# Two hybrid layers: delta-rule/HGRN mixing, MLP, convolution, PEER experts, final norm

A Trainium2 kernel in Tile, and a series of changes to it. Each change is traced through the code, then its result is given.

The kernel processes 256 tokens of width 1024 as two chunks of 128, whose residuals are `h[0]` and `h[1]`. Each chunk passes through `stage_in`, `stage_mix` (`gdn` and `hgrn`), `stage_mlp`, `stage_conv` and `stage_peer`; chunk 1 takes the state tiles `S1`, `S1h`, `halo`, `uhalo` and `xhalo` from chunk 0. TensorE does matmuls and transposes into PSUM, VectorE and ScalarE evacuate and compute, GpSimd gathers expert rows, and weights stream through the three-slot rings `w1` and `w2`. Tile derives every semaphore from the reads and writes, and a tile waits for a slot of its tag in its pool. SBUF pools are stacked on a left and a right side and are closed as stages end, so that later pools reuse their bytes.

## The inputs

The reference program's inputs, by name, type and shape:

~~~text
x: float32 [1, 256, 1024]
p: float32 [1, 1, 256, 256]
pre_mix_norm: float32 [1, 1024]
w_in: float32 [1, 1024, 4104]
gdn_conv: float32 [1, 4, 1536]
gdn_a_log: float32 [1, 4]
gdn_dt_bias: float32 [1, 4]
gdn_norm: float32 [1, 128]
hgrn_lb_logits: float32 [1, 512]
hgrn_norm: float32 [1, 128]
w_out: float32 [1, 1024, 1024]
post_mix_norm: float32 [1, 1024]
pre_mlp_norm: float32 [1, 1024]
w_mlp_up: float32 [1, 1024, 4096]
w_mlp_down: float32 [1, 4096, 1024]
post_mlp_norm: float32 [1, 1024]
w_ple_proj: float32 [1, 256, 1024]
ple_norm: float32 [1, 1024]
w_ple_gate: float32 [1, 1024, 1024]
meta_tokens_2: float32 [16, 1024]
norm_mix_g_2: float32 [1, 1024]
w_in_2: float32 [1, 1024, 2560]
sc_conv_w_2: float32 [1, 3, 512]
cf_conv_w_2: float32 [1, 31, 512]
cf_conv_b_2: float32 [1, 512]
cf_ln_g_2: float32 [1, 512]
cf_ln_b_2: float32 [1, 512]
out_norm_g_sc_2: float32 [1, 512]
out_norm_g_cf_2: float32 [1, 512]
w_out_2: float32 [1, 1024, 1024]
norm_ffn_g_2: float32 [1, 1024]
peer_w_q_2: float32 [1, 1024, 2048]
peer_sub_keys_2: float32 [1, 8, 2, 128, 128]
peer_u_2: float32 [1, 16384, 1024]
peer_v_2: float32 [1, 16384, 1024]
final_norm_g_2: float32 [1024]
~~~

## The kernel

This version passes the check below.

~~~python
from contextlib import ExitStack
import concourse.bass as bass
import concourse.tile as tile
from concourse import mybir
from concourse._compat import with_exitstack
import concourse._compat as _compat
def _warn_once_fixed(msg, *args, **kwargs):
    pass
_compat.warn_once_per_call_stack = _warn_once_fixed
_compat.log.warn_once_per_call_stack = _warn_once_fixed
FT = mybir.dt.float32
BF = mybir.dt.bfloat16
I32 = mybir.dt.int32
U32 = mybir.dt.uint32
AF = mybir.ActivationFunctionType
OP = mybir.AluOpType
AX = mybir.AxisListType
P = 128
T = 256
D = 1024
KT = D // P
EPS = 1e-6
NEG = -3.0e38
N_META = 16
TM = T + N_META
DBG = None
@with_exitstack
def body(ctx: ExitStack, tc: tile.TileContext, A, out):
    nc = tc.nc
    V, S, G, PE = nc.vector, nc.scalar, nc.gpsimd, nc.tensor
    def dbg(name, t, view=lambda o: o):
        if DBG is not None and name in DBG:
            nc.sync.dma_start(view(DBG[name]), t)
    def pool(name, bufs=1, side="left"):
        return tc.tile_pool(name=name, bufs=bufs, side=side, reuse_waits="tile")
    consts = ctx.enter_context(pool("consts"))
    resid = ctx.enter_context(pool("resid"))
    def psum(name, bufs, cx=ctx):
        return cx.enter_context(tc.tile_pool(name=name, bufs=bufs, space=bass.MemoryType.PSUM))
    class Stream:
        def __init__(self, name, pmm, ptp=None, small=None, scratch=None, ring=None, xp=None):
            self.pmm, self.ptp, self.small, self.scratch, self.ring, self.xp = pmm, ptp, small, scratch, ring, xp
            self.name = name
        def mm(self, shape=(P, 512)):
            return self.pmm.tile(list(shape), FT, name="mm" + self.name, tag="mm")
        def tp(self):
            if self.ptp is None:
                return self.mm((P, 4, P))
            return self.ptp.tile([P, 4, P], FT, name="tp" + self.name, tag="tp")
    def bc(ap, n):
        return bass.AP(tensor=ap.tensor, offset=ap.offset, ap=[[0, P], [1, n]])
    h = []
    for c in range(2):
        t = resid.tile([P, D], FT, name=f"h{c}")
        nc.sync.dma_start(t, A["x"][0, c * P:(c + 1) * P, :])
        h.append(t)
    w2p = ctx.enter_context(pool("w2", 3, "right"))
    w1ctx = ctx.enter_context(ExitStack())
    w1p = w1ctx.enter_context(pool("w1", 3, "right"))
    p0mm, p0tp, p1mm = psum("p0mm", 2), psum("p0tp", 1), psum("p1mm", 2)
    mixps = ctx.enter_context(ExitStack())
    pg, ph = psum("pg", 2, mixps), psum("ph", 1, mixps)
    def load_w(Z, w, c0, n, kt=KT, k0=0):
        t = Z.ring.tile([P, kt, n], FT, name="w", tag="w")
        nc.sync.dma_start(t, w.rearrange("(k p) n -> p k n", p=P)[:, k0:k0 + kt, c0:c0 + n])
        return t
    ident = consts.tile([P, P], FT, name="ident")
    upper = consts.tile([P, P], FT, name="upper")
    negm = consts.tile([P, P], FT, name="negm")
    lev = consts.tile([P, 8, P], FT, name="lev")
    ones = consts.tile([P, P], FT, name="ones")
    mhalf = consts.tile([P, 8], FT, name="mhalf")
    cols = [consts.tile([P, P], FT, name=f"cols{i}") for i in range(2)]
    iota16 = consts.tile([P, 16], FT, name="iota16")
    adt = consts.tile([P, 8], FT, name="adt")
    gnorm = consts.tile([P, P], FT, name="gnorm")
    hnorm = consts.tile([P, P], FT, name="hnorm")
    at = {}
    with ExitStack() as st:
        tp_ = st.enter_context(pool("init"))
        ji = tp_.tile([P, P], I32, name="ji")
        G.iota(ji, pattern=[[1, P]], base=0, channel_multiplier=-1)
        V.tensor_scalar(ident, ji, 0.0, None, op0=OP.is_equal)
        rowsrc = [("pre_mix_norm", 8), ("pre_mlp_norm", 8), ("norm_mix_g_2", 8), ("norm_ffn_g_2", 8),
                  ("gdn_conv", 48), ("sc_conv_w_2", 12), ("cf_conv_b_2", 4), ("cf_ln_g_2", 4), ("cf_ln_b_2", 4),
                  ("out_norm_g_sc_2", 4), ("out_norm_g_cf_2", 4), ("hgrn_lb_logits", 4)]
        rows = [tp_.tile([P, P], FT, name=f"rows{i}") for i in range(2)]
        V.memset(rows[0], 0.0)
        V.memset(rows[1], 0.0)
        r = 0
        for name, n in rowsrc:
            a = A[name]
            nc.scalar.dma_start(rows[0][r:r + n, :], bass.AP(tensor=a.tensor, offset=a.offset, ap=[[P, n], [1, P]]))
            at[name] = (0, r)
            r += n
        a = A["cf_conv_w_2"]
        nc.scalar.dma_start(rows[1][:124, :], bass.AP(tensor=a.tensor, offset=a.offset, ap=[[P, 124], [1, P]]))
        at["cf_conv_w_2"] = (1, 0)
        nc.scalar.dma_start(adt[:, 0:4], bc(A["gdn_a_log"], 4))
        nc.scalar.dma_start(adt[:, 4:8], bc(A["gdn_dt_bias"], 4))
        nc.scalar.dma_start(gnorm, bc(A["gdn_norm"], P))
        nc.scalar.dma_start(hnorm, bc(A["hgrn_norm"], P))
        for i in range(2):
            pt = p0tp.tile([P, 4, P], FT, name="ptc", tag="tp")[:, 0, :]
            PE.transpose(pt, rows[i], ident)
            V.tensor_copy(cols[i], pt)
        V.tensor_scalar(upper, ji, 0.0, None, op0=OP.is_ge)
        V.tensor_scalar(negm, upper, 1.0, 1.0e30, op0=OP.subtract, op1=OP.mult)
        strict = tp_.tile([P, P], FT, name="strict")
        V.tensor_scalar(strict, ji, 0.0, None, op0=OP.is_gt)
        ii = tp_.tile([P, P], I32, name="ii")
        jj = tp_.tile([P, P], I32, name="jj")
        G.iota(ii, pattern=[[1, P]], base=0, channel_multiplier=0)
        G.iota(jj, pattern=[[0, P]], base=0, channel_multiplier=1)
        xj = tp_.tile([P, P], I32, name="xj")
        V.tensor_tensor(xj, ii, jj, op=OP.bitwise_xor)
        xf = tp_.tile([P, P], FT, name="xf")
        V.tensor_tensor(xf, xj, strict, op=OP.mult)
        for l in range(8):
            V.tensor_scalar(lev[:, l, :], xf, float(2 ** l) - 0.5, None, op0=OP.is_ge)
        for l in range(7):
            V.tensor_sub(lev[:, l, :], lev[:, l, :], lev[:, l + 1, :])
        V.memset(ones, 1.0)
        V.memset(mhalf, -0.5)
        G.iota(iota16, pattern=[[1, 16]], base=0, channel_multiplier=0, allow_small_or_imprecise_dtypes=True)
    def col(name, i, n=1):
        b, r0 = at[name]
        return cols[b][:, r0 + i:r0 + i + n]
    pr = ctx.enter_context(pool("peer"))
    carry = ctx.enter_context(pool("carry"))
    st = []
    for c in range(2):
        st.append(Stream(str(c), (p0mm, p1mm)[c], (p0tp, None)[c],
                         small=ctx.enter_context(pool(f"small{c}", 2)),
                         scratch=ctx.enter_context(pool(f"scratch{c}", 2 - c)),
                         ring=(w1p, w2p)[c], xp=ctx.enter_context(pool(f"xT{c}", 2 - c))))
    ain = ctx.enter_context(pool("ain", 2))
    aout1 = ctx.enter_context(pool("aout1"))
    mixctx = ctx.enter_context(ExitStack())
    Zg = Stream("g", pg, small=mixctx.enter_context(pool("smallg", 2)))
    Zh = Stream("h", ph, small=mixctx.enter_context(pool("smallh", 2)))
    mixp, mix2 = mixctx.enter_context(pool("mp")), mixctx.enter_context(pool("m2", 2))
    a0ctx = ctx.enter_context(ExitStack())
    aouts = [a0ctx.enter_context(pool("aout0")), aout1]
    def gain(pl, name, tag, n=D):
        t = pl.tile([P, n], FT, name="gain", tag=tag)
        nc.sync.dma_start(t, bc(A[name], n))
        return t
    def rsqrt_of(Z, ss, n, scale, np_=P):
        t = Z.small.tile([P, n], FT, name="rs", tag=f"rs{n}")
        G.tensor_scalar(t[:np_], ss[:np_], scale, EPS, op0=OP.mult, op1=OP.add)
        r_ = Z.small.tile([P, n], FT, name="rr", tag=f"rr{n}")
        G.tensor_tensor(r_[:np_], t[:np_], mhalf[:np_, :n], op=OP.pow)
        return r_
    def row_rstd(Z, x, n=D, np_=P):
        jk = Z.scratch.tile([P, n], FT, name="jk", tag="jk")
        ss = Z.small.tile([P, 1], FT, name="ss", tag="ss")
        S.activation(jk[:np_], x, AF.Square, accum_out=ss[:np_])
        return rsqrt_of(Z, ss, 1, 1.0 / n, np_)
    def transpose_in(Z, dst, x, n, g=None, np_=P, c0=0):
        for k0 in range(0, n, 4):
            m = min(4, n - k0)
            pt = Z.tp()
            for k in range(m):
                PE.transpose(pt[:, k, :np_], x[:np_, (k0 + k) * P:(k0 + k + 1) * P], ident[:np_, :np_])
            d = dst[:, k0:k0 + m, c0:c0 + np_]
            if g is None:
                S.copy(d, pt[:, :m, :np_])
            else:
                V.tensor_tensor(d, pt[:, :m, :np_],
                                g[:, k0:k0 + m][:, :, None].to_broadcast([P, m, np_]), op=OP.mult)
    def norm_T(Z, dst, x, gname, np_=P, c0=0):
        r_ = row_rstd(Z, x[:np_], np_=np_)
        xs = Z.scratch.tile([P, D], FT, name="xs", tag="jk")
        V.tensor_scalar(xs[:np_], x[:np_], r_[:np_], None, op0=OP.mult)
        transpose_in(Z, dst, xs, KT, g=col(gname, 0, 8), np_=np_, c0=c0)
    def nat512(Z, xT, w, c0):
        ps = Z.mm()
        for kh in range(2):
            wt = load_w(Z, w, c0, 512, kt=4, k0=kh * 4)
            for k in range(4):
                PE.matmul(ps, xT[:, kh * 4 + k, :], wt[:, k, :], start=kh + k == 0, stop=kh * 4 + k == 7)
        return ps
    def trans_blocks(Z, xT, w, c0, nb, n, evac):
        for b0 in range(0, nb, 2):
            wt = load_w(Z, w, c0 + b0 * P, 2 * P)
            for b in range(2):
                ps = Z.mm()
                for k in range(KT):
                    PE.matmul(ps[:, :n], wt[:, k, b * P:(b + 1) * P], xT[:, k, :n], start=k == 0, stop=k == KT - 1)
                evac(b0 + b, ps[:, :n])
    def post_norm_add(Z, y, c, gt):
        r_ = row_rstd(Z, y)
        V.scalar_tensor_tensor(y, y, r_, gt, op0=OP.mult, op1=OP.mult)
        V.tensor_add(h[c], h[c], y)
    def head4(ap):
        return ap[:, :, None].to_broadcast([P, 4, P])
    def over4(ap):
        return ap[:, None, :].to_broadcast([P, 4, P])
    S1 = carry.tile([P, 4, P], FT, name="S1")
    S1h = carry.tile([P, 4, P], FT, name="S1h")
    halo = carry.tile([P, 12, 3], FT, name="halo")
    uhalo = carry.tile([P, 4, 30], FT, name="uhalo")
    xhalo = carry.tile([P, 4, 2], FT, name="xhalo")
    ea = carry.tile([P, 4], FT, name="ea")
    lb = carry.tile([P, 4], FT, name="lb")
    olb = carry.tile([P, 4], FT, name="olb")
    def stage_in(c):
        o = {}
        Z = st[c]
        if True:
            m2, aout = ain, aouts[c]
            xT = Z.xp.tile([P, KT, P], FT, name="xT", tag="xT")
            norm_T(Z, xT, h[c], "pre_mix_norm")
            w_in = A["w_in"][0]
            cv = aout.tile([P, 3, 4, P], FT, name="cv")
            cur = {}
            def conv(blk, ps):
                q = m2.tile([P, P + 3], FT, name="qkvT")
                if c == 0:
                    V.memset(q[:, 0:3], 0.0)
                else:
                    V.tensor_copy(q[:, 0:3], halo[:, blk, :])
                S.copy(q[:, 3:], ps)
                if c == 0:
                    V.tensor_copy(halo[:, blk, :], q[:, P:])
                y = cv[:, blk // 4, blk % 4, :]
                V.tensor_scalar(y, q[:, 0:P], col("gdn_conv", blk), None, op0=OP.mult)
                for k in range(1, 4):
                    V.scalar_tensor_tensor(y, q[:, k:k + P], col("gdn_conv", k * 12 + blk), y,
                                           op0=OP.mult, op1=OP.add)
                if blk % 4 == 3:
                    S.activation(cv[:, blk // 4], cv[:, blk // 4], AF.Silu)
            trans_blocks(Z, xT, w_in, 0, 12, P, conv)
            o["cv"] = cv
            z = aout.tile([P, 512], FT, name="z")
            ab = aout.tile([P, 8], FT, name="ab")
            for i in (1, 0):
                wt = load_w(Z, w_in, 1536 + 260 * i, 260)
                ps = Z.mm()
                for k in range(KT):
                    PE.matmul(ps[:, :260], xT[:, k, :], wt[:, k, :], start=k == 0, stop=k == KT - 1)
                if i == 0:
                    S.activation(z[:, :260], ps[:, :260], AF.Silu)
                else:
                    V.tensor_copy(ab, ps[:, 252:260])
                    S.activation(z[:, 260:], ps[:, :252], AF.Silu)
            fT = aout.tile([P, 4, P], FT, name="fT")
            trans_blocks(Z, xT, w_in, 2056, 4, P, lambda b, ps: V.tensor_copy(fT[:, b, :], ps))
            qT = aout.tile([P, 4, P], FT, name="qT")
            trans_blocks(Z, xT, w_in, 3080, 4, P, lambda b, ps: S.activation(qT[:, b, :], ps, AF.Silu))
            iN = aout.tile([P, 512], FT, name="iN")
            V.tensor_copy(iN, nat512(Z, xT, w_in, 2568))
            gN = aout.tile([P, 512], FT, name="gN")
            S.activation(gN, nat512(Z, xT, w_in, 3592), AF.Silu)
            o.update(z=z, ab=ab, fT=fT, qT=qT, iN=iN, gN=gN)
        return o
    def gdn(c, a, mp, m2):
        cv = a["cv"]
        Z = Zg
        if c == 0:
            S.activation(ea, adt[:, 0:4], AF.Exp)
        beta = mp.tile([P, 4], FT, name="beta")
        S.activation(beta, a["ab"][:, 4:8], AF.Sigmoid)
        t = mp.tile([P, 4], FT, name="sp0")
        V.tensor_add(t, a["ab"][:, 0:4], adt[:, 4:8])
        u = mp.tile([P, 4], FT, name="sp1")
        S.activation(u, t, AF.Abs)
        S.activation(u, u, AF.Exp, scale=-1.0)
        S.activation(u, u, AF.Ln, bias=1.0)
        V.scalar_tensor_tensor(u, t, 0.0, u, op0=OP.max, op1=OP.add)
        gdec = mp.tile([P, 4], FT, name="gdec")
        V.scalar_tensor_tensor(gdec, u, -1.0, ea, op0=OP.mult, op1=OP.mult)
        nat = []
        for s in range(3):
            pt = Z.tp()
            for b in range(4):
                PE.transpose(pt[:, b, :], cv[:, s, b, :], ident)
            if s < 2:
                xn = mp.tile([P, 4, P], FT, name=f"nat{s}", tag=f"nat{s}")
                S.copy(xn, pt)
                sq = m2.tile([P, 4, P], FT, name="sq", tag="t4")
                V.tensor_mul(sq, xn, xn)
                ss = Z.small.tile([P, 4], FT, name="ss4")
                V.tensor_reduce(ss, sq, axis=AX.X, op=OP.add)
                rr = rsqrt_of(Z, ss, 4, 1.0)
                if s == 0:
                    V.tensor_scalar(rr, rr, float(P) ** -0.5, None, op0=OP.mult)
                V.tensor_tensor(xn, xn, head4(rr), op=OP.mult)
            else:
                xn = mp.tile([P, 4, P], FT, name="vb")
                V.tensor_tensor(xn, pt, head4(beta), op=OP.mult)
            nat.append(xn)
        qn, kn, vb = nat
        qkT = []
        for s in range(2):
            pt = Z.tp()
            for b in range(4):
                PE.transpose(pt[:, b, :], nat[s][:, b, :], ident)
            xt_ = mp.tile([P, 4, P], FT, name=f"qk{s}T")
            S.copy(xt_, pt)
            qkT.append(xt_)
        qnT, knT = qkT
        gcR = Z.mm((P, 4, P))
        for b in range(4):
            PE.matmul(gcR[:, b, :], gdec[:, b:b + 1].to_broadcast([P, P]), upper, start=True, stop=True)
        bR = Z.mm((P, 4, P))
        for b in range(4):
            PE.matmul(bR[:, b, :], beta[:, b:b + 1].to_broadcast([P, P]), ident, start=True, stop=True)
        gs = mp.tile([P, 4, P], FT, name="gs")
        S.copy(gs, gcR)
        kbT = m2.tile([P, 4, P], FT, name="kbT", tag="t4")
        V.tensor_tensor(kbT, bR, knT, op=OP.mult)
        gd = m2.tile([P, 4, P], FT, name="gd", tag="t4")
        V.tensor_tensor(gd, gs, over4(ident), op=OP.mult)
        gc = mp.tile([P, 4], FT, name="gc")
        V.tensor_reduce(gc, gd, axis=AX.X, op=OP.add)
        dt = mp.tile([P, 4, P], FT, name="dt")
        for b in range(4):
            V.scalar_tensor_tensor(dt[:, b, :], gs[:, b, :], gc[:, b:b + 1], negm, op0=OP.subtract, op1=OP.min)
        S.activation(dt, dt, AF.Exp)
        kb = Z.mm((P, 4, P))
        for b in range(4):
            PE.matmul(kb[:, b, :], knT[:, b, :], kbT[:, b, :], start=True, stop=True)
        NT = mp.tile([P, 4, P], FT, name="NT")
        V.tensor_tensor(NT, kb, dt, op=OP.mult)
        qk = Z.mm((P, 4, P))
        for b in range(4):
            PE.matmul(qk[:, b, :], knT[:, b, :], qnT[:, b, :], start=True, stop=True)
        qkd = mp.tile([P, 4, P], FT, name="qkd")
        V.tensor_tensor(qkd, qk, dt, op=OP.mult)
        X = m2.tile([P, 4, P], FT, name="X", tag="X")
        nm = m2.tile([P, 4, P], FT, name="nm", tag="nm")
        V.tensor_tensor(nm, NT, over4(lev[:, 0, :]), op=OP.mult)
        V.tensor_tensor(X, over4(ident), nm, op=OP.subtract)
        pt = Z.tp()
        for b in range(4):
            PE.transpose(pt[:, b, :], X[:, b, :], ident)
        Tm = m2.tile([P, 4, P], FT, name="Tm", tag="Tm")
        S.copy(Tm, pt)
        for l in range(1, 7):
            nm = m2.tile([P, 4, P], FT, name="nm", tag="nm")
            V.tensor_tensor(nm, NT, over4(lev[:, l, :]), op=OP.mult)
            py = Z.mm((P, 4, P))
            for b in range(4):
                PE.matmul(py[:, b, :], nm[:, b, :], Tm[:, b, :], start=True, stop=True)
            y = mp.tile([P, 4, P], FT, name="y", tag="y")
            S.copy(y, py)
            pz = Z.mm((P, 4, P))
            for b in range(4):
                PE.matmul(pz[:, b, :], y[:, b, :], X[:, b, :], start=True, stop=True)
            X2 = m2.tile([P, 4, P], FT, name="X", tag="X")
            V.tensor_tensor(X2, X, pz, op=OP.subtract)
            if l < 6:
                pz2 = Z.mm((P, 4, P))
                for b in range(4):
                    PE.matmul(pz2[:, b, :], X[:, b, :], y[:, b, :], start=True, stop=True)
                T2 = m2.tile([P, 4, P], FT, name="Tm", tag="Tm")
                V.tensor_tensor(T2, Tm, pz2, op=OP.subtract)
                Tm = T2
            X = X2
        o = mp.tile([P, 4, P], FT, name="oa", tag="nat0")
        vn = mp.tile([P, 4, P], FT, name="vn", tag="y")
        if c == 0:
            pu = Z.mm((P, 4, P))
            for b in range(4):
                PE.matmul(pu[:, b, :], X[:, b, :], vb[:, b, :], start=True, stop=True)
            S.copy(vn, pu)
            po = Z.mm((P, 4, P))
            for b in range(4):
                PE.matmul(po[:, b, :], qkd[:, b, :], vn[:, b, :], start=True, stop=True)
            V.tensor_copy(o, po)
            kt = mp.tile([P, 4], FT, name="kt")
            V.tensor_tensor(kt, gs[:, :, P - 1], gc, op=OP.subtract)
            S.activation(kt, kt, AF.Exp)
            V.tensor_tensor(kn, kn, head4(kt), op=OP.mult)
            p1 = Z.mm((P, 4, P))
            for b in range(4):
                PE.matmul(p1[:, b, :], kn[:, b, :], vn[:, b, :], start=True, stop=True)
            S.copy(S1, p1)
        else:
            eg = mp.tile([P, 4], FT, name="eg")
            S.activation(eg, gc, AF.Exp)
            V.tensor_mul(eg, eg, beta)
            V.tensor_tensor(kn, kn, head4(eg), op=OP.mult)
            pw = Z.mm((P, 4, P))
            for b in range(4):
                PE.matmul(pw[:, b, :], kn[:, b, :], X[:, b, :], start=True, stop=True)
            wT = m2.tile([P, 4, P], FT, name="wT", tag="Tm")
            V.tensor_scalar(wT, pw, -1.0, None, op0=OP.mult)
            pu = Z.mm((P, 4, P))
            for b in range(4):
                PE.matmul(pu[:, b, :], X[:, b, :], vb[:, b, :], start=True, stop=False)
                PE.matmul(pu[:, b, :], wT[:, b, :], S1[:, b, :], start=False, stop=True)
            S.copy(vn, pu)
            S.activation(gs, gs, AF.Exp)
            qg = m2.tile([P, 4, P], FT, name="qg", tag="t4")
            V.tensor_tensor(qg, qnT, gs, op=OP.mult)
            po = Z.mm((P, 4, P))
            for b in range(4):
                PE.matmul(po[:, b, :], qg[:, b, :], S1[:, b, :], start=True, stop=False)
                PE.matmul(po[:, b, :], qkd[:, b, :], vn[:, b, :], start=False, stop=True)
            V.tensor_copy(o, po)
        return o
    def hgrn(c, a, mp, m2):
        Z = Zh
        fT, qT, iN = a["fT"], a["qT"], a["iN"]
        if c == 0:
            lgt = col("hgrn_lb_logits", 0, 4)
            V.tensor_sub(lb, lgt, lgt)
            S.activation(lb, lb, AF.Exp)
            lr = mp.tile([P, 4], FT, name="lr")
            V.reciprocal(lr, lb)
            V.tensor_mul(lb, lb, lr)
            V.tensor_sub(lb, lb, lb)
            V.tensor_scalar(olb, lb, -1.0, 1.0, op0=OP.mult, op1=OP.add)
        kT = mp.tile([P, 4, P], FT, name="kT")
        S.activation(kT, fT, AF.Sigmoid, scale=-1.0)
        V.tensor_tensor(kT, kT, head4(olb), op=OP.mult)
        ca = mp.tile([P, 4, P], FT, name="ca")
        cc = mp.tile([P, 4, P], FT, name="cc", tag="cc")
        X_ = mp.tile([P, 4, P], FT, name="Xh")
        Q_ = mp.tile([P, 4, P], FT, name="Qh")
        S.activation(X_, fT, AF.Abs)
        S.activation(X_, X_, AF.Exp, scale=-1.0)
        S.activation(X_, X_, AF.Ln, bias=1.0)
        V.scalar_tensor_tensor(ca, fT, 0.0, X_, op0=OP.min, op1=OP.subtract)
        K_ = fT
        V.tensor_scalar(K_, fT, -1.0, 80.0, op0=OP.mult, op1=OP.min)
        S.activation(K_, K_, AF.Exp)
        V.tensor_tensor(K_, K_, head4(lb), op=OP.mult)
        S.activation(X_, K_, AF.Ln, bias=1.0)
        V.tensor_add(ca, ca, X_)
        V.memset(cc, 0.0)
        att = mp.tile([P, 4, P], FT, name="att")
        pa = Z.mm((P, 4, P))
        for b in range(4):
            PE.matmul(pa[:, b, :], kT[:, b, :], qT[:, b, :], start=True, stop=True)
        V.tensor_tensor(att, pa, over4(ident), op=OP.mult)
        for l in range(7):
            s = 1 << l
            def halves(t):
                v_ = t.rearrange("p h (n two s) -> p (h n) two s", two=2, s=s)
                return v_[:, :, 0, :], v_[:, :, 1, :]
            aL, aR = halves(ca)
            cL, cR = halves(cc)
            xL, xR = halves(X_)
            S.activation(xL, cL, AF.Exp)
            S.activation(xR, aR, AF.Exp)
            V.tensor_mul(Q_, qT, X_)
            V.tensor_mul(K_, kT, X_)
            pa = Z.mm((P, 4, P))
            for b in range(4):
                PE.matmul(pa[:, b, :], K_[:, b, :], Q_[:, b, :], start=True, stop=True)
            V.copy_predicated(att, over4(lev[:, l, :]).bitcast(U32), pa)
            n = 4 * P // (2 * s)
            V.tensor_tensor(cL, cL, aR[:, :, s - 1:s].to_broadcast([P, n, s]), op=OP.add)
            V.tensor_tensor(aR, aR, aL[:, :, s - 1:s].to_broadcast([P, n, s]), op=OP.add)
        o = mp.tile([P, 4, P], FT, name="ob", tag="cc")
        if c == 0:
            S.activation(X_, cc, AF.Exp)
            V.tensor_mul(K_, kT, X_)
            pt = Z.tp()
            for b in range(4):
                PE.transpose(pt[:, b, :], K_[:, b, :], ident)
            ksn = mp.tile([P, 4, P], FT, name="ksn", tag="Xh")
            S.copy(ksn, pt)
            p1 = Z.mm((P, 4, P))
            for b in range(4):
                PE.matmul(p1[:, b, :], ksn[:, b, :], iN[:, b * P:(b + 1) * P], start=True, stop=True)
            S.copy(S1h, p1)
        else:
            S.activation(X_, ca, AF.Exp)
            V.tensor_mul(Q_, qT, X_)
        po = Z.mm((P, 4, P))
        for b in range(4):
            PE.matmul(po[:, b, :], att[:, b, :], iN[:, b * P:(b + 1) * P], start=True, stop=c == 0)
            if c == 1:
                PE.matmul(po[:, b, :], Q_[:, b, :], S1h[:, b, :], start=False, stop=True)
        V.tensor_copy(o, po)
        return o
    def stage_mix(c, a):
        rows_ = slice(c * P, (c + 1) * P)
        mixT = st[c].xp.tile([P, KT, P], FT, name="mixT", tag="xT")
        for i in range(2):
            o = (gdn, hgrn)[i](c, a, mixp, mix2)
            Z, gt, wn = ((Zg, a["z"], gnorm), (Zh, a["gN"], hnorm))[i]
            dbg(("oa_raw", "ob_raw")[i], o, lambda o: o[rows_].rearrange("p (h d) -> p h d", h=4))
            sq = mix2.tile([P, 4, P], FT, name="sq", tag=("t4", "t4h")[i], bufs=2 - i)
            V.tensor_mul(sq, o, o)
            ss = Z.small.tile([P, 4], FT, name="ss4")
            V.tensor_reduce(ss, sq, axis=AX.X, op=OP.add)
            rr = rsqrt_of(Z, ss, 4, 1.0 / P)
            V.tensor_tensor(o, o, head4(rr), op=OP.mult)
            V.tensor_tensor(o, o, over4(wn), op=OP.mult)
            V.tensor_tensor(o, o, gt.rearrange("p (h d) -> p h d", h=4), op=OP.mult)
            dbg("mix", o, lambda q: q[rows_, i * 512:(i + 1) * 512].rearrange("p (h d) -> p h d", h=4))
            transpose_in(Z, mixT[:, i * 4:(i + 1) * 4, :], o.rearrange("p h d -> p (h d)"), 4)
        return mixT
    def stage_mlp(c, mixT):
        Z = st[c]
        rows_ = slice(c * P, (c + 1) * P)
        with ExitStack() as mx:
            mp = mx.enter_context(pool("mlp"))
            m2 = mx.enter_context(pool("mlp2", 2))
            m1 = mp
            gt = gain(m1, "post_mix_norm", "gb")
            y = mp.tile([P, D], FT, name="y", tag="y")
            for n in range(2):
                S.copy(y[:, n * 512:(n + 1) * 512], nat512(Z, mixT, A["w_out"][0], n * 512))
            post_norm_add(Z, y, c, gt)
            dbg("h1", h[c], lambda o: o[rows_])
            xT = Z.xp.tile([P, KT, P], FT, name="xT", tag="xT")
            norm_T(Z, xT, h[c], "pre_mlp_norm")
            uT = mp.tile([P, 32, P], FT, name="uT")
            def relu2(b, ps):
                r_ = m2.tile([P, P], FT, name="relu")
                S.activation(r_, ps, AF.Relu)
                V.tensor_mul(uT[:, b, :], r_, r_)
            trans_blocks(Z, xT, A["w_mlp_up"][0], 0, 32, P, relu2)
            acc = [Z.mm() for i in range(2)]
            for kc in range(16):
                wt = load_w(Z, A["w_mlp_down"][0], 0, D, kt=2, k0=kc * 2)
                for k in range(2):
                    kk = kc * 2 + k
                    for n in range(2):
                        PE.matmul(acc[n], uT[:, kk, :], wt[:, k, n * 512:(n + 1) * 512], start=kk == 0, stop=kk == 31)
            y = mp.tile([P, D], FT, name="y", tag="y")
            for n in range(2):
                S.copy(y[:, n * 512:(n + 1) * 512], acc[n])
            gt = gain(m1, "post_mlp_norm", "gb")
            post_norm_add(Z, y, c, gt)
            dbg("h2", h[c], lambda o: o[rows_])
            gt = gain(m1, "ple_norm", "gb")
            pn = mp.tile([P, 2 * P], FT, name="pn")
            nc.sync.dma_start(pn, A["p"][0, 0, rows_, :])
            pT = mp.tile([P, 2, P], FT, name="pT")
            transpose_in(Z, pT, pn, 2)
            wt = load_w(Z, A["w_ple_proj"][0], 0, D, kt=2)
            e = mp.tile([P, D], FT, name="e", tag="y")
            for n in range(2):
                ps = Z.mm()
                for k in range(2):
                    PE.matmul(ps, pT[:, k, :], wt[:, k, n * 512:(n + 1) * 512], start=k == 0, stop=k == 1)
                S.copy(e[:, n * 512:(n + 1) * 512], ps)
            r_ = row_rstd(Z, e)
            V.scalar_tensor_tensor(e, e, r_, gt, op0=OP.mult, op1=OP.mult)
            xT = Z.xp.tile([P, KT, P], FT, name="xT", tag="xT")
            transpose_in(Z, xT, h[c], KT)
            for n in range(2):
                ns = slice(n * 512, (n + 1) * 512)
                sg = m1.tile([P, 512], FT, name="sg")
                S.activation(sg, nat512(Z, xT, A["w_ple_gate"][0], n * 512), AF.Sigmoid)
                V.tensor_mul(sg, sg, e[:, ns])
                V.tensor_add(h[c][:, ns], h[c][:, ns], sg)
            dbg("h3", h[c], lambda o: o[rows_])
    def stage_conv(c):
        Z = st[c]
        rows_ = slice(c * P, (c + 1) * P)
        M = N_META if c == 0 else 0
        W = P + M
        with ExitStack() as mx:
            mp = mx.enter_context(pool("cv"))
            m2 = mx.enter_context(pool("cv2", 2))
            x2 = mp.tile([P, KT, W], FT, name="x2")
            if c == 0:
                mt = mp.tile([P, D], FT, name="mt")
                nc.sync.dma_start(mt[:N_META], A["meta_tokens_2"])
                norm_T(Z, x2, mt, "norm_mix_g_2", np_=N_META, c0=0)
            norm_T(Z, x2, h[c], "norm_mix_g_2", c0=M)
            w2 = A["w_in_2"][0]
            uc = mp.tile([P, 4, 30 + P], FT, name="uc")
            if c == 0:
                V.memset(uc[:, :, :14], 0.0)
            else:
                V.tensor_copy(uc[:, :, :30], uhalo)
            sg = mp.tile([P, 4, W], FT, name="sgg")
            trans_blocks(Z, x2, w2, 2048, 4, W, lambda b, ps: S.activation(sg[:, b, :], ps, AF.Sigmoid))
            cf = mp.tile([P, 4, P], FT, name="cf")
            def conv31(b, ps):
                V.tensor_tensor(uc[:, b, 30 - M:], ps, sg[:, b, :], op=OP.mult)
                V.tensor_scalar(cf[:, b, :], uc[:, b, 0:P], col("cf_conv_w_2", b), col("cf_conv_b_2", b),
                                op0=OP.mult, op1=OP.add)
                for k in range(1, 31):
                    V.scalar_tensor_tensor(cf[:, b, :], uc[:, b, k:k + P], col("cf_conv_w_2", k * 4 + b), cf[:, b, :],
                                           op0=OP.mult, op1=OP.add)
            trans_blocks(Z, x2, w2, 1536, 4, W, conv31)
            xv = mp.tile([P, 4, 2 + P], FT, name="xv")
            xm = mp.tile([P, 4, W], FT, name="xm")
            trans_blocks(Z, x2, w2, 0, 4, W, lambda b, ps: S.copy(xm[:, b, :], ps))
            def cxv(b, ps):
                if c == 0:
                    V.tensor_tensor(xv[:, b, :], ps[:, M - 2:], xm[:, b, M - 2:], op=OP.mult)
                else:
                    V.tensor_tensor(xv[:, b, 2:], ps, xm[:, b, :], op=OP.mult)
            if c == 1:
                V.tensor_copy(xv[:, :, 0:2], xhalo)
            trans_blocks(Z, x2, w2, 1024, 4, W, cxv)
            if c == 0:
                V.tensor_copy(uhalo, uc[:, :, P:])
                V.tensor_copy(xhalo, xv[:, :, P:])
            sc = mp.tile([P, 4, P], FT, name="sc")
            def conv3(b, ps):
                V.tensor_scalar(sc[:, b, :], xv[:, b, 0:P], col("sc_conv_w_2", b), None, op0=OP.mult)
                for k in range(1, 3):
                    V.scalar_tensor_tensor(sc[:, b, :], xv[:, b, k:k + P], col("sc_conv_w_2", k * 4 + b),
                                           sc[:, b, :], op0=OP.mult, op1=OP.add)
                V.tensor_tensor(sc[:, b, :], ps, sc[:, b, :], op=OP.mult)
            trans_blocks(Z, x2[:, :, M:], w2, 512, 4, P, conv3)
            def part_sum(src, scale, bias):
                ps = Z.mm()
                for b in range(4):
                    PE.matmul(ps[:, :P], ones, src[:, b, :], start=b == 0, stop=b == 3)
                o = m2.tile([P, P], FT, name="psm_")
                V.tensor_scalar(o, ps[:, :P], scale, bias, op0=OP.mult, op1=OP.add)
                return o
            def part_rstd(src):
                sq = mp.tile([P, 4, P], FT, name="sqc")
                V.tensor_mul(sq, src, src)
                ms = part_sum(sq, 1.0 / 512, EPS)
                S.activation(ms, ms, AF.Sqrt)
                o = m2.tile([P, P], FT, name="rstdc")
                V.reciprocal(o, ms)
                return o
            y2 = Z.xp.tile([P, KT, P], FT, name="y2", tag="xT")
            mu = part_sum(cf, 1.0 / 512, 0.0)
            V.tensor_tensor(cf, cf, over4(mu), op=OP.subtract)
            rs = part_rstd(cf)
            V.tensor_tensor(cf, cf, over4(rs), op=OP.mult)
            for b in range(4):
                S.activation(cf[:, b, :], cf[:, b, :], AF.Silu, scale=col("cf_ln_g_2", b), bias=col("cf_ln_b_2", b))
            for i, (src, gn) in enumerate(((sc, "out_norm_g_sc_2"), (cf, "out_norm_g_cf_2"))):
                rs = part_rstd(src)
                V.tensor_tensor(src, src, over4(rs), op=OP.mult)
                V.tensor_tensor(y2[:, i * 4:(i + 1) * 4, :], src, head4(col(gn, 0, 4)), op=OP.mult)
            for n in range(2):
                ns = slice(n * 512, (n + 1) * 512)
                V.tensor_tensor(h[c][:, ns], nat512(Z, y2, A["w_out_2"][0], n * 512), h[c][:, ns], op=OP.add)
            dbg("h4", h[c], lambda o: o[rows_])
    hn = [pr.tile([P, D], FT, name=f"hn{c}") for c in range(2)]
    idx = [pr.tile([P, P], I32, name=f"idx{c}") for c in range(2)]
    gates = [pr.tile([P, 8, 16], FT, name=f"gates{c}") for c in range(2)]
    act = [pr.tile([P, P], FT, name=f"act{c}") for c in range(2)]
    skT = []
    def keys(Z, mp):
        t = mp.tile([P, 16, P], FT, name="skT")
        src = A["peer_sub_keys_2"][0].rearrange("h s n d -> n (h s) d")
        for i in range(2):
            sk = Z.scratch.tile([P, 8, P], FT, name="sk", tag="jk")
            nc.sync.dma_start(sk, src[:, i * 8:(i + 1) * 8, :])
            for g in range(2):
                pt = Z.tp()
                for k in range(4):
                    PE.transpose(pt[:, k, :], sk[:, g * 4 + k, :], ident)
                S.copy(t[:, i * 8 + g * 4:i * 8 + (g + 1) * 4, :], pt)
        return t
    key_t = []
    def stage_hn(c, mp):
        rows_ = slice(c * P, (c + 1) * P)
        if True:
            Z = st[c]
            Z.ring = w2p
            nc.sync.dma_start(hn[c], bc(A["norm_ffn_g_2"], D))
            if not key_t:
                key_t.append(keys(Z, mp))
            skT = key_t[0]
            r_ = row_rstd(Z, h[c])
            V.scalar_tensor_tensor(hn[c], h[c], r_, hn[c], op0=OP.mult, op1=OP.mult)
            xT = Z.xp.tile([P, KT, P], FT, name="xT", tag="xT")
            transpose_in(Z, xT, hn[c], KT)
            dbg("hn4", hn[c], lambda o: o[rows_])
        return xT, skT
    def route(c, hd, xT, skT, m2):
        Z = st[c]
        if True:
            if True:
                qh = m2.tile([P, 2, P], FT, name="qh")
                trans_blocks(Z, xT, A["peer_w_q_2"][0], hd * 256, 2, P, lambda b, ps: S.copy(qh[:, b, :], ps))
                ps = Z.mm()
                sc = m2.tile([P, 2, P], FT, name="scores")
                for s in range(2):
                    PE.matmul(ps[:, s * P:(s + 1) * P], qh[:, s, :], skT[:, hd * 2 + s, :], start=True, stop=True)
                S.copy(sc, ps[:, :2 * P].rearrange("p (s n) -> p s n", s=2))
                v16 = m2.tile([P, 2, 16], FT, name="v16")
                i16 = m2.tile([P, 2, 16], U32, name="i16")
                def top16(v_, i_, x_):
                    V.max(v_[:, 0:8], x_)
                    V.max_index(i_[:, 0:8], v_[:, 0:8], x_)
                    V.match_replace(x_, v_[:, 0:8], x_, NEG)
                    V.max(v_[:, 8:16], x_)
                    V.max_index(i_[:, 8:16], v_[:, 8:16], x_)
                for s in range(2):
                    top16(v16[:, s, :], i16[:, s, :], sc[:, s, :])
                cand = m2.tile([P, 16, 16], FT, name="cand")
                V.tensor_tensor(cand, v16[:, 0, :][:, :, None].to_broadcast([P, 16, 16]),
                                v16[:, 1, :][:, None, :].to_broadcast([P, 16, 16]), op=OP.add)
                vals = m2.tile([P, 16], FT, name="vals")
                pos = m2.tile([P, 16], U32, name="pos")
                top16(vals, pos, cand.rearrange("p a b -> p (a b)"))
                gt_ = gates[c][:, hd, :]
                V.tensor_scalar(gt_, vals, vals[:, 0:1], None, op0=OP.subtract)
                sm = m2.tile([P, 1], FT, name="sm")
                S.activation(gt_, gt_, AF.Exp, accum_out=sm)
                V.reciprocal(sm, sm)
                V.tensor_scalar(gt_, gt_, sm, None, op0=OP.mult)
                sel = []
                for s in range(2):
                    pi = m2.tile([P, 16], U32, name="pi")
                    if s == 0:
                        V.tensor_single_scalar(pi, pos, 4, op=OP.logical_shift_right)
                    else:
                        V.tensor_single_scalar(pi, pos, 15, op=OP.bitwise_and)
                    pf = m2.tile([P, 16], FT, name="pf")
                    V.tensor_copy(pf, pi)
                    ef = m2.tile([P, 16], FT, name="ef")
                    V.tensor_copy(ef, i16[:, s, :])
                    eq = m2.tile([P, 16, 16], FT, name="eq")
                    V.tensor_tensor(eq, pf[:, :, None].to_broadcast([P, 16, 16]),
                                    iota16[:, None, :].to_broadcast([P, 16, 16]), op=OP.is_equal)
                    V.tensor_tensor(eq, eq, ef[:, None, :].to_broadcast([P, 16, 16]), op=OP.mult)
                    es = m2.tile([P, 16], FT, name=f"es{s}")
                    V.tensor_reduce(es, eq, axis=AX.X, op=OP.add)
                    sel.append(es)
                V.scalar_tensor_tensor(idx[c][:, hd * 16:(hd + 1) * 16], sel[0], 128.0, sel[1],
                                       op0=OP.mult, op1=OP.add)
    def experts(c, hd, acc, gb, wk):
        hs = slice(hd * 16, hd * 16 + 16)
        for s in range(hd * 16, hd * 16 + 16):
            rw = gb.tile([P, D], FT, name="rw")
            G.indirect_dma_start(out=rw, out_offset=None, in_=A["peer_u_2"][0],
                                 in_offset=bass.IndirectOffsetOnAxis(ap=idx[c][:, s:s + 1], axis=0))
            V.tensor_tensor_reduce(rw, rw, hn[c], 1.0, 0.0, OP.mult, OP.add, accum_out=act[c][:, s:s + 1])
        wg = wk.tile([P, 16], FT, name="wg", bufs=2)
        S.activation(wg, act[c][:, hs], AF.Gelu_apprx_tanh)
        V.tensor_mul(wg, wg, gates[c][:, hd, :])
        for k in range(16):
            s = hd * 16 + k
            rw = gb.tile([P, D], FT, name="rw")
            G.indirect_dma_start(out=rw, out_offset=None, in_=A["peer_v_2"][0],
                                 in_offset=bass.IndirectOffsetOnAxis(ap=idx[c][:, s:s + 1], axis=0))
            if VDVE(c, k):
                V.scalar_tensor_tensor(h[c], rw, wg[:, k:k + 1], h[c], op0=OP.mult, op1=OP.add)
            else:
                dg = wk.tile([P, P], FT, name="dg", bufs=3)
                S.activation(dg, ident, AF.Copy, scale=wg[:, k:k + 1])
                first = hd == 0 and not any(not VDVE(c, j) for j in range(k))
                last = hd == 7 and not any(not VDVE(c, j) for j in range(k + 1, 16))
                for n in range(2):
                    PE.matmul(acc[:, n * 512:(n + 1) * 512], dg, rw[:, n * 512:(n + 1) * 512], start=first, stop=last)
    def stage_peer(c, mp, m2, gb, wk):
        rows_ = slice(c * P, (c + 1) * P)
        xT, skT = stage_hn(c, mp)
        acc = pva.tile([P, D], FT, name="vacc")
        for hd in range(8):
            route(c, hd, xT, skT, m2)
            experts(c, hd, acc, gb, wk)
        dbg("idx", idx[c], lambda o: o[rows_])
        dbg("gates", gates[c], lambda o: o[rows_].rearrange("p (h k) -> p h k", h=8))
        for n in range(2):
            ns = slice(n * 512, (n + 1) * 512)
            V.tensor_tensor(h[c][:, ns], acc[:, ns], h[c][:, ns], op=OP.add)
        dbg("h5", h[c], lambda o: o[rows_])
        nc.sync.dma_start(hn[c], bc(A["final_norm_g_2"], D))
        r_ = row_rstd(st[c], h[c])
        V.scalar_tensor_tensor(h[c], h[c], r_, hn[c], op0=OP.mult, op1=OP.mult)
        nc.sync.dma_start(out[0, rows_, :], h[c])
    with tc.high_priority(offset=100000):
        a0 = stage_in(0)
        mixT0 = stage_mix(0, a0)
    a0ctx.close()
    a1 = stage_in(1)
    mixT1 = stage_mix(1, a1)
    mixps.close()
    with tc.high_priority(offset=100000):
        stage_mlp(0, mixT0)
        stage_conv(0)
        w1ctx.close()
        rt = ctx.enter_context(pool("rt", 1, "right"))
        rt2 = ctx.enter_context(pool("rt2", 2, "right"))
        gb = ctx.enter_context(pool("gb", 6, "right"))
        wk = ctx.enter_context(pool("wk", 1, "right"))
        pva = psum("pva", 1)
        stage_peer(0, rt, rt2, gb, wk)
    mixctx.close()
    stage_mlp(1, mixT1)
    stage_conv(1)
    stage_peer(1, rt, rt2, gb, wk)
def VDVE(c, k):
    return k % 2 == 1
_INS = ["x", "p", "pre_mix_norm", "w_in", "gdn_conv", "gdn_a_log", "gdn_dt_bias", "gdn_norm", "hgrn_lb_logits",
        "hgrn_norm", "w_out", "post_mix_norm", "pre_mlp_norm", "w_mlp_up", "w_mlp_down", "post_mlp_norm",
        "w_ple_proj", "ple_norm", "w_ple_gate", "meta_tokens_2", "norm_mix_g_2", "w_in_2", "sc_conv_w_2",
        "cf_conv_w_2", "cf_conv_b_2", "cf_ln_g_2", "cf_ln_b_2", "out_norm_g_sc_2", "out_norm_g_cf_2", "w_out_2",
        "norm_ffn_g_2", "peer_w_q_2", "peer_sub_keys_2", "peer_u_2", "peer_v_2", "final_norm_g_2"]
def kernel(**inputs):
    import numpy as np
    import concourse.bacc as bacc
    from concourse.bass_utils import run_bass_kernel_spmd
    nc = bacc.Bacc("TRN2", target_bir_lowering=False, num_devices=1)
    arrays, args = {}, {}
    for name in _INS:
        a = np.ascontiguousarray(inputs[name])
        arrays[f"in_{name}_dram"] = a
        args[name] = nc.dram_tensor(f"in_{name}_dram", a.shape, mybir.dt.from_np(a.dtype), kind="ExternalInput").ap()
    out = nc.dram_tensor("out_0_dram", (1, T, D), FT, kind="ExternalOutput").ap()
    with tile.TileContext(nc) as tc:
        body(tc, args, out)
    r = run_bass_kernel_spmd(nc, [arrays], core_ids=[0])
    return r.results[0]["out_0_dram"]
~~~

## The check

Each version is built for the chip and then run in the instruction-level simulator with its race detector on. The run must end, and the outputs must be finite and agree with the reference within bounds. A version can fail by a data race (a PSUM bank conflict among them), a semaphore race, a deadlock, NaN or inf, wrong values, a read of memory that it has not written, or a refusal by the build. The simulator fills memory that was never written with NaN and refuses most reads of bytes that still belong to an earlier tile. Tile gives a tile its slot at its first write; tiles of one tag take their slots in the order in which the code first writes them, while other ready work may be reordered; a deadlock over slots is found when the kernel is built.

## Change 1, to the kernel above

~~~diff
--- before.py
+++ after.py
@@ -359,7 +359,7 @@
                 V.tensor_tensor(T2, Tm, pz2, op=OP.subtract)
                 Tm = T2
             X = X2
-        o = mp.tile([P, 4, P], FT, name="oa", tag="nat0")
+        o = mp.tile([P, 4, P], FT, name="oa")
         vn = mp.tile([P, 4, P], FT, name="vn", tag="y")
         if c == 0:
             pu = Z.mm((P, 4, P))
@@ -418,7 +418,7 @@
         S.activation(kT, fT, AF.Sigmoid, scale=-1.0)
         V.tensor_tensor(kT, kT, head4(olb), op=OP.mult)
         ca = mp.tile([P, 4, P], FT, name="ca")
-        cc = mp.tile([P, 4, P], FT, name="cc", tag="cc")
+        cc = mp.tile([P, 4, P], FT, name="cc")
         X_ = mp.tile([P, 4, P], FT, name="Xh")
         Q_ = mp.tile([P, 4, P], FT, name="Qh")
         S.activation(X_, fT, AF.Abs)
~~~

The change gives the `gdn` result `o` a slot of its own under the name `oa` instead of the `nat0` tag, and drops the explicit tag from `cc` in `hgrn`. Two things are to be checked: whether the additional `oa` slot in `mixp` still fits in SBUF beside the pools open with it, and whether `cc` is last read before `ob`, tagged `cc`, is first written.

`oa` is 4 * 128 * 4 = 2,048 bytes per partition, so `mixp` grows from 33,024 to 35,072. The fullest moment is `stage_mlp(0, mixT0)`, after `a0ctx.close()`: consts 8,320, resid 8,192, `w1` and `w2` 49,920, peer 11,264, carry 4,864, scratch and xT pools 24,576, `ain` 1,088, `aout1` 16,416, small pools 768, `mixp` 35,072, `mix2` 18,432, both mlp pools 29,696. The sum is 208,608. The Trainium skill's SBUF page leaves about 208 KiB, 212,992 bytes, so the slot fits. `stage_mix` needs 195,328 and `stage_peer(0, ...)` 198,048.

A tile without `tag=` takes its name as its tag, so `cc` and `ob` still share one slot. `ob` is first written by `V.tensor_copy(o, po)`, the last operation of `hgrn`. Before it stand every access of `cc`: the memset, seven trips over `cL`, and for `c == 0` `S.activation(X_, cc, AF.Exp)`. None of them reads `o`, so `cc` is released without waiting for `ob`, and the copy is held until that release.

Verdict: it passes the check.

Result: the version passed the check.

## Change 2, to the kernel above

~~~diff
--- before.py
+++ after.py
@@ -660,12 +660,12 @@
         if True:
             Z = st[c]
             Z.ring = w2p
-            nc.sync.dma_start(hn[c], bc(A["norm_ffn_g_2"], D))
+            gt = gain(Z.scratch, "norm_ffn_g_2", "jk")
             if not key_t:
                 key_t.append(keys(Z, mp))
             skT = key_t[0]
             r_ = row_rstd(Z, h[c])
-            V.scalar_tensor_tensor(hn[c], h[c], r_, hn[c], op0=OP.mult, op1=OP.mult)
+            V.scalar_tensor_tensor(hn[c], h[c], r_, gt, op0=OP.mult, op1=OP.mult)
             xT = Z.xp.tile([P, KT, P], FT, name="xT", tag="xT")
             transpose_in(Z, xT, hn[c], KT)
             dbg("hn4", hn[c], lambda o: o[rows_])
@@ -760,9 +760,9 @@
             ns = slice(n * 512, (n + 1) * 512)
             V.tensor_tensor(h[c][:, ns], acc[:, ns], h[c][:, ns], op=OP.add)
         dbg("h5", h[c], lambda o: o[rows_])
-        nc.sync.dma_start(hn[c], bc(A["final_norm_g_2"], D))
+        gfin = gain(st[c].scratch, "final_norm_g_2", "jk")
         r_ = row_rstd(st[c], h[c])
-        V.scalar_tensor_tensor(h[c], h[c], r_, hn[c], op0=OP.mult, op1=OP.mult)
+        V.scalar_tensor_tensor(h[c], h[c], r_, gfin, op0=OP.mult, op1=OP.mult)
         nc.sync.dma_start(out[0, rows_, :], h[c])
     with tc.high_priority(offset=100000):
         a0 = stage_in(0)
~~~

The change loads the `norm_ffn_g_2` and `final_norm_g_2` gains into `jk` tiles of the stream's scratch pool instead of into `hn[c]`. Two things are to be checked: whether `keys` can obtain slots for its `sk` tiles in `scratch0` while `gt` is live, and whether `row_rstd` can obtain a `jk` slot in each stream's scratch pool before `gt` or `gfin` is last read.

`pool(f"scratch{c}", 2 - c)` gives `scratch0` two `jk` slots and `scratch1` one. In `stage_hn(0, ...)` `gt` holds one slot. The two `sk` tiles of `keys` pass one after the other through the second, because their transposes need nothing from `gt`, and the `jk` of `row_rstd` follows them. Stream 0 therefore advances, and its `gfin` with the next `jk` also fills two of two.

In `stage_hn(1, ...)` `key_t` is filled, so `keys` is not called. `gt` takes the only slot of `scratch1`. `S.activation(jk[:np_], x, AF.Square, accum_out=ss[:np_])` needs a slot for `jk`: one of one is held by `gt`. `gt` is released after `V.scalar_tensor_tensor(hn[c], h[c], r_, gt, ...)`, which needs `r_`, which needs `ss`, which that activation writes. The circle is closed.

Without `hn[1]` there is no `xT`, so the `w` loads of heads 0 to 2 fill `w2` and head 3's load waits. `gfin` in `stage_peer(1, ...)` forms the same circle, but it is a later `jk` tile and comes second.

Verdict: it deadlocks.

Result: the version deadlocked.

~~~text
DeadlockException: Deadlock detected!
Tile jk_6395 (needed by I-6397, InstActivation from kernel.py::158) is waiting for a slot of tag 'jk' (without tag= or offset=, a tile's tag is its name) of pool 'scratch1' (bufs=1); all of that tag's slots are held by gain_6393.
Tile w_7210 (needed by I-7211, InstDMACopy from kernel.py::65) is waiting for a slot of tag 'w' (without tag= or offset=, a tile's tag is its name) of pool 'w2' (bufs=3); all of that tag's slots are held by w_6418, w_6682, w_6946.
If the tiles on a line above must be live at the same time, raise bufs= for their tag or give some of them another tag.
  line 806, in kernel: with tile.TileContext(nc) as tc:
~~~

## Change 3, to the kernel above

~~~diff
--- before.py
+++ after.py
@@ -35,14 +35,14 @@
         return tc.tile_pool(name=name, bufs=bufs, side=side, reuse_waits="tile")
     consts = ctx.enter_context(pool("consts"))
     resid = ctx.enter_context(pool("resid"))
-    def psum(name, bufs, cx=ctx):
-        return cx.enter_context(tc.tile_pool(name=name, bufs=bufs, space=bass.MemoryType.PSUM))
+    def psum(name, bufs, cx=ctx, side="left"):
+        return cx.enter_context(tc.tile_pool(name=name, bufs=bufs, side=side, space=bass.MemoryType.PSUM))
     class Stream:
         def __init__(self, name, pmm, ptp=None, small=None, scratch=None, ring=None, xp=None):
             self.pmm, self.ptp, self.small, self.scratch, self.ring, self.xp = pmm, ptp, small, scratch, ring, xp
             self.name = name
         def mm(self, shape=(P, 512)):
-            return self.pmm.tile(list(shape), FT, name="mm" + self.name, tag="mm")
+            return self.pmm.tile(list(shape), FT, name="mm" + self.name, tag="mm" if self.pmm is not p0tp else "tp")
         def tp(self):
             if self.ptp is None:
                 return self.mm((P, 4, P))
@@ -57,9 +57,11 @@
     w2p = ctx.enter_context(pool("w2", 3, "right"))
     w1ctx = ctx.enter_context(ExitStack())
     w1p = w1ctx.enter_context(pool("w1", 3, "right"))
-    p0mm, p0tp, p1mm = psum("p0mm", 2), psum("p0tp", 1), psum("p1mm", 2)
+    p0tp, p1mm = psum("p0tp", 1), psum("p1mm", 2)
     mixps = ctx.enter_context(ExitStack())
     pg, ph = psum("pg", 2, mixps), psum("ph", 1, mixps)
+    p0ctx = ctx.enter_context(ExitStack())
+    p0mm = psum("p0mm", 2, p0ctx, "right")
     def load_w(Z, w, c0, n, kt=KT, k0=0):
         t = Z.ring.tile([P, kt, n], FT, name="w", tag="w")
         nc.sync.dma_start(t, w.rearrange("(k p) n -> p k n", p=P)[:, k0:k0 + kt, c0:c0 + n])
~~~

The change moves `p0mm` to the right side of PSUM under its own `p0ctx`, opened after `pg` and `ph`, and makes `mm` choose its tag by pool. Two things are to be checked: whether `mixps.close()` may release `pg` and `ph` while `p0mm` stays open, leaving two adjacent banks for `pva`, and whether `mm` gives every stream a tag its pool has banks for.

One `mm` or `tp` tile is 512 fp32 per partition, one 2 KiB bank; the Trainium skill's PSUM page gives eight banks. From the left, `p0tp` takes bank 0, `p1mm` 1 and 2, `pg` 3 and 4, `ph` 5; from the right, `p0mm` takes 6 and 7. All eight are used and none twice. `pg` and `ph` are the top of the left stack, and `p0mm` stands on the other side, as `w1` does when `w1ctx.close()` runs under open left pools. `mixps.close()` thus frees banks 3 to 5 in one run. `vacc` is 1024 fp32, two banks, so `pva` gets 3 and 4, and each 512-column matmul stays in one bank.

The four streams hold `p0mm`, `p1mm`, `pg` and `ph` as `pmm`. None is `p0tp`, so `mm` always picks "mm", with 2, 2, 2 and 1 banks. `p0tp` is bound in `body` before the first `Stream` is made. Stream 0's transposes still use tag "tp" in their own bank, and `acc` in `stage_mlp` still finds two banks.

Verdict: it passes the check.

Result: the version passed the check.
